# A change to a kernel

A Trainium2 kernel in Tile. Each change is traced through the code before it is run; then its result is given, and at the end why.

## The reference

~~~python
import numpy as np
def setup_inputs():
    n_experts, capacity, hidden, expert_hidden = 8, 256, 512, 2048
    return {
        "x": np.random.randn(n_experts, capacity, hidden).astype(np.float32),
        "w1": np.random.randn(n_experts, hidden, expert_hidden).astype(np.float32),
        "w2": np.random.randn(n_experts, expert_hidden, hidden).astype(np.float32),
        "b1": np.random.randn(n_experts, expert_hidden).astype(np.float32),
        "b2": np.random.randn(n_experts, hidden).astype(np.float32),
    }
def reference(x: np.ndarray, w1: np.ndarray, w2: np.ndarray,
              b1: np.ndarray, b2: np.ndarray) -> np.ndarray:
    h = np.matmul(x, w1) + b1[:, np.newaxis, :]
    h = np.maximum(h, 0)
    return (np.matmul(h, w2) + b2[:, np.newaxis, :]).astype(np.float32)
import numpy as _np_drawn
_drawn = setup_inputs
def setup_inputs():
    _np_drawn.random.seed(5911908)
    return _drawn()
~~~

## The kernel

This version passes the check below.

~~~python
from contextlib import ExitStack
import concourse.bass as bass
import concourse.tile as tile
from concourse import bass_utils, mybir
from concourse._compat import with_exitstack
@with_exitstack
def kernel_body(
    ctx: ExitStack,
    tc: tile.TileContext,
    x: bass.AP,
    w1: bass.AP,
    w2: bass.AP,
    b1: bass.AP,
    b2: bass.AP,
    out: bass.AP,
):
    nc = tc.nc
    fp32 = mybir.dt.float32
    fp16 = mybir.dt.float16
    relu_of = mybir.ActivationFunctionType.Relu
    E, T, H = x.shape
    M = w1.shape[2]
    P = 128
    nTB = T // P
    nKC = H // P
    nJ = M // P
    B = 32
    nB = P // B
    LAG = 3
    NW = 3
    NX = 4
    NH = LAG + 1
    NPH = 4
    GROUPS = {0: 4, 4: 2}
    GROUP_OF = {f + i: (f, n) for f, n in GROUPS.items() for i in range(n)}
    FIRST = {0: 1, 1: 1, 2: 2, 4: 4}
    X_OF = {f + i: (f, n, i) for f, n in FIRST.items() for i in range(n)}
    HALVED = (E - 2, E - 1)
    CUT = nJ // 2
    nQ = 2
    QJ = nJ // nQ
    ENDS = nTB * nQ
    def sb(name, shape, dt=fp16):
        return nc.alloc_sbuf_tensor(name, shape, dt).ap()
    w1_f = sb("w1sb", [P, NW * nKC * M + nJ])
    w1_sb = w1_f[:, 0 : NW * nKC * M].rearrange("p (n kc m) -> p n kc m", n=NW, kc=nKC)
    w2_sb = sb("w2sb", [P, NW, nJ, H])
    hT = sb("hTsb", [P, NH, nJ, T])
    xT = sb("xTsb", [P, NX, nKC, T])
    x16 = {f: sb(f"x16_{f}", [P, n * nTB, H]) for f, n in FIRST.items()}
    grouped = {f: sb(f"outg{f}", [P, n * nTB, H], fp32) for f, n in GROUPS.items()}
    pair = [sb(f"pair{i}", [P, nTB, H], fp32) for i in range(2)]
    b2_sb = sb("b2sb", [1, E * H])
    b1_rows = sb("b1rows", [E * nB, M // nB], fp32)
    b1T = sb("b1T", [P, nJ * B + nB - 1], fp32)
    ident = sb("ident", [P, P])
    ones1 = sb("ones1", [1, P])
    steps = hT[:, NH - 1, 0 : B * B // T, :].rearrange("p a (n c) -> p (a n) c", c=B)
    steps_turned = hT[:, NH - 1, B * B // T : 2 * B * B // T, :].rearrange(
        "p a (n c) -> p (a n) c", c=B)
    ph = [nc.alloc_psum_tensor(f"ph{i}", [P, 512], fp32).ap() for i in range(NPH)]
    po = nc.alloc_psum_tensor("po", [P, 2, nTB, 512], fp32).ap()
    def sem(name):
        return nc.alloc_semaphore(name)
    s_xg = {f: sem(f"s_xg{f}") for f in FIRST}
    s_w1 = [sem(f"s_w1_{e}") for e in range(E)]
    s_w2 = {(e, h): sem(f"s_w2_{e}_{h}") for e in range(E) for h in range(2 if e in HALVED else 1)}
    s_b1 = sem("s_b1")
    s_b2 = sem("s_b2")
    s_out = {e: sem(f"s_out{e}") for e in (0, 4, E - 2)}
    memsets = sem("memsets")
    turned_steps = sem("turned_steps")
    made_ident = sem("made_ident")
    cast = sem("cast")
    halves = sem("halves")
    pt_full = sem("pt_full")
    xT_full = sem("xT_full")
    b1T_full = sem("b1T_full")
    w1_in = sem("w1_in")
    w2_in = sem("w2_in")
    ph_full = sem("ph_full")
    ph_free = sem("ph_free")
    po_full = sem("po_full")
    po_free_a = sem("po_free_a")
    po_free_d = sem("po_free_d")
    def rows_of(e):
        return P // GROUP_OF[e][1] if e in GROUP_OF else P
    def x_rows(e):
        return FIRST[X_OF[e][0]] * nTB
    def relu(e, j):
        rows = rows_of(e)
        R = x_rows(e)
        to, columns = hT[:, e % NH, j, :], ph[j % NPH][:, 0:T]
        if T // rows > R:
            m = T // rows // R
            to = to.rearrange("p (m r i) -> p m r i", m=m, r=R)
            columns = columns.rearrange("p (r i m) -> p m r i", r=R, m=m)
        else:
            m = R // (T // rows)
            to = to.rearrange("p (r i m) -> p r i m", m=m, i=rows // m)
            columns = columns.rearrange("p (m r i) -> p r i m", m=m, i=rows // m)
        at = j * B + e * nB + nB - 1
        return nc.scalar.activation(
            out=to, in_=columns, func=relu_of, bias=b1T[:, at : at + 1], scale=1.0)
    def result(e):
        if e in GROUP_OF:
            first, n = GROUP_OF[e]
            return grouped[first], (e - first) * (P // n), P // n, n
        return pair[e - (E - 2)], 0, P, 1
    def evict(e, tb, k, copy):
        t, at, rows, split = result(e)
        return copy(
            out=t[at : at + rows, tb * split + k, :],
            in_=po[k * rows : (k + 1) * rows, e % 2, tb, 0:H])
    def pieces(e, tb, on_scalar):
        split = result(e)[3]
        lo = min(2, split) if e == 0 and tb == 0 else (split if tb else 0)
        return range(0, lo) if on_scalar else range(lo, split)
    def out_of(first, n):
        return out[first : first + n].rearrange("e (p r) h -> (e p) r h", r=n * nTB)
    x32 = {e: pair[e] for e in range(2)}
    x32[2] = grouped[0][:, 0 : FIRST[2] * nTB, :]
    def x_of(first):
        n = FIRST[first]
        return x[first : first + n].rearrange("e (p r) h -> (e p) r h", r=n * nTB)
    def run_sync():
        s = nc.sync
        for first in (0, 1, 2):
            s.dma_start(out=x32[first], in_=x_of(first)).then_inc(s_xg[first], 16)
            if first == 1:
                s.dma_start(
                    out=b1_rows, in_=b1.rearrange("e (b i) -> (e b) i", b=nB)).then_inc(s_b1, 16)
        for step in range(E + LAG):
            if step < E:
                s.wait_ge(s_w1[step], 16)
                s.sem_inc(w1_in, 1)
            if step >= LAG:
                e = step - LAG
                for h in range(2):
                    if (e, h) in s_w2:
                        s.wait_ge(s_w2[e, h], 16)
                    s.sem_inc(w2_in, nQ // 2)
                    if e == E - 1 and h == 0:
                        s.wait_ge(po_free_a, E)
                        s.wait_ge(po_free_d, E)
                        s.dma_start(out=out_of(E - 2, 1), in_=pair[0]).then_inc(s_out[E - 2], 16)
    def run_gpsimd():
        g = nc.gpsimd
        def load_w1(e):
            if e >= NW:
                g.wait_ge(ph_full, nJ * (e - NW + 1))
            g.dma_start(
                out=w1_sb[:, e % NW], in_=w1[e].rearrange("(p kc) m -> p kc m", kc=nKC)
            ).then_inc(s_w1[e], 16)
        def load_w2(e):
            if e >= NW:
                g.wait_ge(po_full, ENDS * (e - NW + 1))
            src = w2[e].rearrange("(p j) h -> p j h", j=nJ)
            cuts = (0, CUT, nJ) if e in HALVED else (0, nJ)
            for h, (lo, hi) in enumerate(zip(cuts, cuts[1:])):
                g.dma_start(
                    out=w2_sb[:, e % NW, lo:hi], in_=src[:, lo:hi]).then_inc(s_w2[e, h], 16)
        load_w1(0)
        g.dma_start(
            out=b2_sb, in_=b2.rearrange("e h -> (e h)").rearrange("(o f) -> o f", o=1)
        ).then_inc(s_b2, 16)
        g.memset(steps, 0.0).then_inc(memsets, 1)
        g.memset(ident, 0.0).then_inc(memsets, 1)
        g.memset(ones1, 1.0).then_inc(memsets, 1)
        g.wait_ge(memsets, 1)
        g.memset(steps.rearrange("p n c -> p (n c)")[:, :: B + 1], 1.0).then_inc(memsets, 1)
        for step in range(1, E + LAG):
            if step < E:
                if step == 4:
                    g.dma_start(out=x16[step], in_=x_of(step)).then_inc(s_xg[step], 16)
                load_w1(step)
            if step >= LAG:
                load_w2(step - LAG)
        g.wait_ge(s_w2[E - 1, 0], 16)
        for first in sorted(GROUPS, reverse=True):
            done = 1 + first + GROUPS[first]
            g.wait_ge(po_free_a, done)
            g.wait_ge(po_free_d, done)
            g.dma_start(out=out_of(first, GROUPS[first]), in_=grouped[first]).then_inc(
                s_out[first], 16)
    def run_scalar():
        a = nc.scalar
        a.sem_inc(ph_free, NPH)
        a.sem_inc(po_free_a, 1)
        a.wait_ge(turned_steps, 1)
        a.wait_ge(memsets, 4)
        for b in range(nB):
            part = slice(b * B, (b + 1) * B)
            ins = a.copy(out=ident[part, part], in_=steps_turned[part, :, 0])
        ins.then_inc(made_ident, 1)
        a.wait_ge(s_xg[2], 16)
        a.copy(out=x16[2], in_=x32[2]).then_inc(cast, 1)
        a.wait_ge(b1T_full, 1)
        for step in range(E + LAG):
            if step < E:
                for j in range(nJ):
                    a.wait_ge(ph_full, nJ * step + j + 1)
                    if j == 0 and step >= NH:
                        a.wait_ge(po_full, ENDS * (step - NH + 1))
                    relu(step, j).then_inc(ph_free, 1)
            if step >= LAG:
                e = step - LAG
                todo = [(tb, k) for tb in range(nTB) for k in pieces(e, tb, True)]
                for n, (tb, k) in enumerate(todo):
                    a.wait_ge(po_full, ENDS * (e + 1) - 1 + tb)
                    if e == E - 1 or e == E - 2:
                        a.wait_ge(halves, 2)
                    ins = evict(e, tb, k, a.copy)
                ins.then_inc(po_free_a, 1)
    def run_vector():
        v = nc.vector
        v.sem_inc(po_free_d, 1)
        v.wait_ge(memsets, 4)
        v.transpose(out=steps_turned, in_=steps).then_inc(turned_steps, 1)
        for e in range(2):
            v.wait_ge(s_xg[e], 16)
            v.tensor_copy(out=x16[e], in_=x32[e]).then_inc(halves, 1)
        for e in range(2):
            v.wait_ge(pt_full, e + 1)
            v.tensor_copy(
                out=xT[:, e],
                in_=ph[2 + e].bitcast(fp16).rearrange("p (kc t) -> p kc t", kc=nKC),
            ).then_inc(xT_full, 1)
        v.wait_ge(s_b1, 16)
        for b in range(nB):
            ins = v.transpose(
                out=b1T[b * B : (b + 1) * B, nB - 1 - b : nB - 1 - b + nJ * B],
                in_=b1_rows.rearrange("r (i j) -> r j i", j=nJ))
        ins.then_inc(b1T_full, 1)
        def turn(e):
            first, n, at = X_OF[e]
            R, wide = n * nTB, P // n
            if at == 0:
                v.wait_ge(*((cast, 1) if first == 2 else (s_xg[first], 16)))
            if e >= NX:
                v.wait_ge(ph_full, nJ * (e - NX + 1))
            to = xT[:, e % NX].rearrange("p kc (r i) -> p kc r i", r=R)
            for half in range(wide // B):
                p0 = at * wide + half * B
                for b in range(nB):
                    src = x16[first][p0 : p0 + B, :, b * (H // nB) : (b + 1) * (H // nB)]
                    ins = v.transpose(
                        out=to[b * B : (b + 1) * B, :, :, half * B : (half + 1) * B],
                        in_=src.rearrange("p r (i kc) -> p kc r i", kc=nKC))
            ins.then_inc(xT_full, 1)
        turn(2)
        turn(3)
        for e in range(E):
            if e + NX < E:
                turn(e + NX)
            todo = [(tb, k) for tb in range(nTB) for k in pieces(e, tb, False)]
            for tb, k in todo:
                v.wait_ge(po_full, ENDS * (e + 1) - 1 + tb)
                ins = evict(e, tb, k, v.tensor_copy)
            ins.then_inc(po_free_d, 1)
    def run_tensor():
        t = nc.tensor
        t.wait_ge(made_ident, 1)
        for e in range(2):
            t.wait_ge(halves, e + 1)
            pt = ph[2 + e].bitcast(fp16).rearrange("p (kc r i) -> p kc r i", kc=nKC, r=nTB)
            for r in range(nTB):
                rows = x16[e][:, r, :].rearrange("p (i kc) -> p kc i", kc=nKC)
                for kc in range(nKC):
                    ins = t.transpose(out=pt[:, kc, r, :], in_=rows[:, kc, :], identity=ident)
            ins.then_inc(pt_full, 1)
        t.wait_ge(xT_full, 2)
        t.wait_ge(memsets, 4)
        t.wait_ge(s_b2, 16)
        mult, mod, least = (getattr(mybir.AluOpType, n) for n in ("mult", "python_mod", "min"))
        xT_f = xT.rearrange("p n kc t -> p (n kc t)")
        w2_f = w2_sb.rearrange("p n j h -> p (n j h)")
        hT_f = hT.rearrange("p n j t -> p (n j t)")
        po_f = po.rearrange("p n tb h -> p (n tb h)")
        names = ("due", "w1_at", "x_at", "due2", "w2_at", "h_at", "o_at", "b_at", "next_e", "all_h", "next_s")
        due, w1_at, x_at, due2, w2_at, h_at, o_at, b_at, next_e, all_h, next_s = (
            t.alloc_register(n) for n in names)
        t.reg_mov(x_at, 0)
        for r in (w1_at, due2, w2_at, h_at, o_at, b_at, next_e):
            t.reg_add(r, x_at, 0)
        t.reg_add(due, x_at, 2)
        t.reg_add(next_s, x_at, 1)
        def val(r, top, low=0):
            return t.snap(r, min_val=low, max_val=top)
        def turn_over(r, by, size):
            t.reg_add(r, r, by)
            t.reg_alu(r, r, size, mod)
        def ahead(*aps, weights=False):
            t.keepalive_nop([t.lower_ap(ap, for_matmul_weights=weights) for ap in aps])
        def w1_cols(at, i, kc):
            return w1_f[:, bass.ds(at + (kc * M + i), M)].rearrange(
                "p (q j) -> p q j", j=nJ)[:, :, 0]
        with t.Fori(0, E + LAG) as s:
            with t.If(s < E):
                turn = val(next_s, E, 1)
                t.wait_ge(w1_in, turn)
                t.wait_ge(xT_full, turn)
                t.reg_add(next_s, next_s, 1)
                x_e = val(x_at, (NX - 1) * nKC * T)
                x_cols = [xT_f[:, bass.ds(x_e + kc * T, T)] for kc in range(nKC)]
                ahead(*x_cols[0:2])
                ahead(*x_cols[2:4])
                with t.Fori(0, nJ // NPH):
                    w1_j = val(w1_at, (NW - 1) * nKC * M + nJ - NPH)
                    for i in range(NPH):
                        if i % 2 == 0:
                            t.wait_ge(ph_free, val(due, E * nJ, 1))
                        for kc in range(nKC):
                            if kc % 2 == 0:
                                ahead(w1_cols(w1_j, i, kc), w1_cols(w1_j, i, kc + 1), weights=True)
                            if i % 2 == 1 and kc == nKC - 1:
                                t.reg_add(due, due, 2)
                            ins = t.matmul(
                                out=ph[i][:, 0:T],
                                lhsT=w1_cols(w1_j, i, kc),
                                rhs=x_cols[kc],
                                start=(kc == 0),
                                stop=(kc == nKC - 1),
                            )
                        ins.then_inc(ph_full, 1)
                    t.reg_add(w1_at, w1_at, NPH)
                turn_over(w1_at, nKC * M - nJ, NW * nKC * M)
                turn_over(x_at, nKC * T, NX * nKC * T)
            with t.If(s >= LAG):
                o = val(o_at, nTB * 512)
                b_e = val(b_at, (E - 1) * H)
                for tb in range(nTB):
                    t.matmul(
                        out=po_f[:, bass.ds(o + tb * 512, H)],
                        lhsT=ones1,
                        rhs=b2_sb[0:1, bass.ds(b_e, H)],
                        start=True,
                        stop=False,
                        skip_group_check=True,
                    )
                with t.Fori(0, nQ):
                    t.reg_add(due2, due2, 1)
                    t.wait_ge(w2_in, val(due2, nQ * E, 1))
                    w_e = val(w2_at, (NW * nJ - QJ) * H)
                    h_e = val(h_at, (NH * nJ - QJ) * T)
                    for tb in range(nTB):
                        for j in range(QJ):
                            ins = t.matmul(
                                out=po_f[:, bass.ds(o + tb * 512, H)],
                                lhsT=hT_f[:, bass.ds(h_e + (j * T + tb * P), P)],
                                rhs=w2_f[:, bass.ds(w_e + j * H, H)],
                                start=False,
                                stop=(j == QJ - 1),
                                skip_group_check=True,
                            )
                        ins.then_inc(po_full, 1)
                    turn_over(w2_at, QJ * H, NW * nJ * H)
                    turn_over(h_at, QJ * T, NH * nJ * T)
                turn_over(o_at, nTB * 512, 2 * nTB * 512)
                t.reg_add(b_at, b_at, H)
                t.reg_add(next_e, next_e, 1)
                t.reg_alu(all_h, next_e, nJ, mult)
                t.reg_add(all_h, all_h, nJ + NPH)
                t.reg_alu(all_h, all_h, E * nJ + NPH, least)
                done, turned = val(next_e, E, 1), val(all_h, E * nJ + NPH, 1)
                t.wait_ge(po_free_a, done)
                t.wait_ge(po_free_d, done)
                t.wait_ge(ph_free, turned)
    with tc.tile_critical(sync_engine=mybir.EngineType.SP, no_gpsimd_drain=True):
        run_gpsimd()
        run_sync()
        run_scalar()
        run_vector()
        run_tensor()
        nc.sync.wait_ge(po_free_a, 1 + E)
        nc.sync.wait_ge(po_free_d, 1 + E)
    last = tc.keep_in_program_order(nc.sync.dma_start(out=out_of(E - 1, 1), in_=pair[1]))
    with tc.issue_after(last.ins):
        landed = nc.sync.alloc_register("landed")
        nc.sync.reg_mov(landed, 16)
        whole = nc.sync.snap(landed, min_val=1, max_val=16)
        for done in s_out.values():
            nc.sync.wait_ge(done, whole)
        nc.sync.sem_inc(memsets, 1)
_INS = ['x', 'w1', 'w2', 'b1', 'b2']
_OUTS = [((8, 256, 512), 'float32')]
def kernel(**inputs):
    import numpy as _np
    import concourse.bacc as _bacc
    import concourse.tile as _tile
    from concourse import mybir as _mybir
    from concourse.bass_utils import run_bass_kernel_spmd as _run
    nc = _bacc.Bacc("TRN2", target_bir_lowering=False, num_devices=1)
    arrays, args = {}, []
    for name in _INS:
        a = _np.ascontiguousarray(inputs[name])
        if a.dtype.kind in "iu":
            a = a.astype(_np.int64)
        arrays[f"in_{name}_dram"] = a
        args.append(nc.dram_tensor(f"in_{name}_dram", a.shape, _mybir.dt.from_np(a.dtype), kind="ExternalInput").ap())
    for i, (shape, dtype) in enumerate(_OUTS):
        dt = _mybir.dt.from_np(_np.dtype(dtype))
        args.append(nc.dram_tensor(f"out_{i}_dram", shape, dt, kind="ExternalOutput").ap())
    with _tile.TileContext(nc) as tc:
        kernel_body(tc, *args)
    r = _run(nc, [arrays], core_ids=[0])
    got = tuple(r.results[0][f"out_{i}_dram"] for i in range(len(_OUTS)))
    return got[0]
~~~

## The check

Each version is built for the chip and then run in the instruction-level simulator with its race detector on. The run must end, and the outputs must be finite and agree with the reference within bounds. A version can fail by a data race, a semaphore race, a deadlock, NaN or inf, wrong values, a read of memory that it has not written, or a refusal by the build. The simulator fills memory that was never written with NaN and refuses most reads of bytes that still belong to an earlier tile. Tile gives a tile its slot at its first write; tiles of one tag take their slots in the order in which the code first writes them, while other ready work may be reordered; a deadlock over slots is found when the kernel is built.

## Change 1, to the kernel above

~~~diff
--- before.py
+++ after.py
@@ -42,16 +42,20 @@
     ENDS = nTB * nQ
     def sb(name, shape, dt=fp16):
         return nc.alloc_sbuf_tensor(name, shape, dt).ap()
+    def sb_twice(name, shape):
+        at = nc.sbuf_base
+        sb(f"{name}_room", shape, fp32)
+        return [nc.alloc_sbuf_tensor_at(name, shape, fp32, offset=at).ap() for _ in range(2)]
     w1_f = sb("w1sb", [P, NW * nKC * M + nJ])
     w1_sb = w1_f[:, 0 : NW * nKC * M].rearrange("p (n kc m) -> p n kc m", n=NW, kc=nKC)
     w2_sb = sb("w2sb", [P, NW, nJ, H])
     hT = sb("hTsb", [P, NH, nJ, T])
     xT = sb("xTsb", [P, NX, nKC, T])
     x16 = {f: sb(f"x16_{f}", [P, n * nTB, H]) for f, n in FIRST.items()}
-    grouped = {f: sb(f"outg{f}", [P, n * nTB, H], fp32) for f, n in GROUPS.items()}
-    pair = [sb(f"pair{i}", [P, nTB, H], fp32) for i in range(2)]
+    grouped = {f: sb_twice(f"outg{f}", [P, n * nTB, H]) for f, n in GROUPS.items()}
+    pair = [sb_twice(f"pair{i}", [P, nTB, H]) for i in range(2)]
     b2_sb = sb("b2sb", [1, E * H])
-    b1_rows = sb("b1rows", [E * nB, M // nB], fp32)
+    b1_rows, b1_rows_early = sb_twice("b1rows", [E * nB, M // nB])
     b1T = sb("b1T", [P, nJ * B + nB - 1], fp32)
     ident = sb("ident", [P, P])
     ones1 = sb("ones1", [1, P])
@@ -105,8 +109,8 @@
     def result(e):
         if e in GROUP_OF:
             first, n = GROUP_OF[e]
-            return grouped[first], (e - first) * (P // n), P // n, n
-        return pair[e - (E - 2)], 0, P, 1
+            return grouped[first][0], (e - first) * (P // n), P // n, n
+        return pair[e - (E - 2)][0], 0, P, 1
     def evict(e, tb, k, copy):
         t, at, rows, split = result(e)
         return copy(
@@ -118,18 +122,13 @@
         return range(0, lo) if on_scalar else range(lo, split)
     def out_of(first, n):
         return out[first : first + n].rearrange("e (p r) h -> (e p) r h", r=n * nTB)
-    x32 = {e: pair[e] for e in range(2)}
-    x32[2] = grouped[0][:, 0 : FIRST[2] * nTB, :]
+    x32 = {e: pair[e][0] for e in range(2)}
+    x32[2] = grouped[0][0][:, 0 : FIRST[2] * nTB, :]
     def x_of(first):
         n = FIRST[first]
         return x[first : first + n].rearrange("e (p r) h -> (e p) r h", r=n * nTB)
     def run_sync():
         s = nc.sync
-        for first in (0, 1, 2):
-            s.dma_start(out=x32[first], in_=x_of(first)).then_inc(s_xg[first], 16)
-            if first == 1:
-                s.dma_start(
-                    out=b1_rows, in_=b1.rearrange("e (b i) -> (e b) i", b=nB)).then_inc(s_b1, 16)
         for step in range(E + LAG):
             if step < E:
                 s.wait_ge(s_w1[step], 16)
@@ -143,7 +142,7 @@
                     if e == E - 1 and h == 0:
                         s.wait_ge(po_free_a, E)
                         s.wait_ge(po_free_d, E)
-                        s.dma_start(out=out_of(E - 2, 1), in_=pair[0]).then_inc(s_out[E - 2], 16)
+                        s.dma_start(out=out_of(E - 2, 1), in_=pair[0][0]).then_inc(s_out[E - 2], 16)
     def run_gpsimd():
         g = nc.gpsimd
         def load_w1(e):
@@ -181,7 +180,7 @@
             done = 1 + first + GROUPS[first]
             g.wait_ge(po_free_a, done)
             g.wait_ge(po_free_d, done)
-            g.dma_start(out=out_of(first, GROUPS[first]), in_=grouped[first]).then_inc(
+            g.dma_start(out=out_of(first, GROUPS[first]), in_=grouped[first][0]).then_inc(
                 s_out[first], 16)
     def run_scalar():
         a = nc.scalar
@@ -366,7 +365,15 @@
                 t.wait_ge(po_free_a, done)
                 t.wait_ge(po_free_d, done)
                 t.wait_ge(ph_free, turned)
-    with tc.tile_critical(sync_engine=mybir.EngineType.SP, no_gpsimd_drain=True):
+    def early(out, in_, landed):
+        load = tc.keep_in_program_order(nc.sync.dma_start(out=out, in_=in_))
+        load.then_inc(landed, 16)
+        tc.no_tile_sem_insts.add(load.ins.name)
+    for first in (0, 1):
+        early(pair[first][1], x_of(first), s_xg[first])
+    early(b1_rows_early, b1.rearrange("e (b i) -> (e b) i", b=nB), s_b1)
+    early(grouped[0][1][:, 0 : FIRST[2] * nTB, :], x_of(2), s_xg[2])
+    with tc.tile_critical(sync_engine=mybir.EngineType.Pool, no_gpsimd_drain=True):
         run_gpsimd()
         run_sync()
         run_scalar()
@@ -374,7 +381,7 @@
         run_tensor()
         nc.sync.wait_ge(po_free_a, 1 + E)
         nc.sync.wait_ge(po_free_d, 1 + E)
-    last = tc.keep_in_program_order(nc.sync.dma_start(out=out_of(E - 1, 1), in_=pair[1]))
+    last = tc.keep_in_program_order(nc.sync.dma_start(out=out_of(E - 1, 1), in_=pair[1][0]))
     with tc.issue_after(last.ins):
         landed = nc.sync.alloc_register("landed")
         nc.sync.reg_mov(landed, 16)
~~~

### Trace

1. Hunks in order.
- Hunk 1 adds `sb_twice`: it reads `nc.sbuf_base`, allocates an fp32 `_room` tensor and returns two tensors at `offset=at`. `grouped`, `pair` and `b1_rows` become pairs of names over one range. Shapes are unchanged.
- Hunk 2: `result` returns name `[0]`.
- Hunk 3: `x32` uses names `[0]`. The four loads on `s_xg[0..2]` and `s_b1` leave `run_sync`.
- Hunks 4 and 5: the stores of `pair[0]` and `grouped[first]` read name `[0]`.
- Hunk 6 adds `early`: four sync DMAs before the critical section, writing names `[1]` and incrementing `s_xg[0]`, `s_xg[1]`, `s_b1`, `s_xg[2]` by 16. `sync_engine` goes from SP to Pool.
- Hunk 7: the last store reads `pair[1][0]`.

2. Space and addresses. Each `_room` tensor has the shape and dtype of the tensor it replaces, so the total stays as it was. Bytes per partition: `w1_f` 49184, `w2_sb` 49152, `hT` 32768, `xT` 8192, `x16` 16384, `grouped` 24576, `pair` 8192, `b2_sb` 8192, `b1_rows` 2048, `b1T` 2060, `ident` and `ones1` 512. The sum is 201260, about 11.5 KiB under 208 KiB. `at` is read before `sb(f"{name}_room", ...)`, so both names start where the free space began. The sizes up to `b2_sb` are all multiples of 32 bytes, so `at` is aligned for fp32. The definitions of `sbuf_base` and `alloc_sbuf_tensor_at` are not printed; the code uses both names as the room's bytes.

3. Do the early loads fill the bytes that the readers read?
- `early(pair[first][1], x_of(first), ...)`: n = 1, r = 2, source [128, 2, 512], equal to `[P, nTB, H]`.
- `early(b1_rows_early, ...)`: source (8·4, 512) = [32, 512], equal to `[E * nB, M // nB]`.
- `early(grouped[0][1][:, 0 : 4, :], x_of(2), ...)`: n = 2, r = 4, source [128, 4, 512], the same slice as `x32[2]`.
All four are fp32 to fp32 with no cast, which is legal on the sync queue. The Trainium skill, DMA: Bandwidth & Descriptors, ties casting and accumulating DMAs to GpSimd, and these four loads are neither.

4. Who writes those bytes under name `[0]` before the first read? Nobody does. `v.tensor_copy(out=x16[e], in_=x32[e])` reads `pair[e][0]`, `a.copy(out=x16[2], in_=x32[2])` reads `grouped[0][0]`, and `v.transpose(... in_=b1_rows.rearrange(...))` reads `b1_rows`, while the DMAs wrote names `[1]`. The two names share `offset=at`, so on the machine the bytes are the loaded data. These are fixed allocations and not pool tiles, so no slot changes owner. Whether the simulator tracks written bytes by address or by tensor name for tensors placed this way is not shown by any printed line. By address the reads find loaded data; by name they would be refused or read NaN. This stays open as a risk.

5. Ordering of the three kinds of read. The removed block contained no waits, only increments, and each increment reappears in `load.then_inc(landed, 16)`.
- Vector: `v.wait_ge(s_xg[e], 16)` precedes the copy for e = 0 and e = 1.
- Scalar: `a.wait_ge(s_xg[2], 16)` precedes the cast.
- Vector: `v.wait_ge(s_b1, 16)` precedes the four `b1T` transposes.
Each of these semaphores has exactly one DMA, going 0 to 16. The same skill page states that only the full 16 means all data landed, and each wait asks for 16. The four loads go to disjoint ranges, so their completion order does not matter. No second increment can satisfy any of these waits. `s_xg[4]` is still raised by the GpSimd load at `step == 4` alone.

6. Can an early increment be lost or unordered at the section's entry? `tc.no_tile_sem_insts.add(load.ins.name)` takes the loads out of Tile's own semaphores, and names `[1]`, placed with the same `name` argument as names `[0]`, are not touched inside the section, so Tile draws no edge from them. The loads can still be in flight when the engines enter. The printed code has no clear of `s_xg` or `s_b1`; they come from `nc.alloc_semaphore` and only count up, and `wait_ge` holds whether the increment lands before or after entry. The entry code of `tile_critical` is not printed. The loads are traced ahead of the section; issued there, they wait on nothing in it, and no cycle forms through them.

7. Do later writes under name `[0]` overtake the early DMA writes or their reads?
- `pair[0][0]` is written by `evict` at e = 6 and `pair[1][0]` at e = 7. Vector's writes follow its own reads, with `halves` waited on by the tensor engine and `po_full` waited on by vector in between. Scalar waits `a.wait_ge(halves, 2)` for e = 6 and 7. `halves` reaches 2 only after both copies, which followed `s_xg[0]` and `s_xg[1]` at 16.
- `grouped[0][0]` is first written at e = 0. Scalar has itself waited `s_xg[2]`, and before its first eviction it waits `po_full`, which the tensor engine raises after waiting for the `xT_full` of vector's `turn(2)`, itself behind `cast`. Vector runs `turn(2)` first, where `at == 0` and `first == 2` give `v.wait_ge(cast, 1)`. That line places every vector eviction after the cast and after the DMA.
- `b1_rows` is never rewritten, and `grouped[4]` has no early load.

8. Neighbours on the sync queue. After the four loads, `run_sync` starts at step 0 with `s.wait_ge(s_w1[0], 16)`, raised by GpSimd's `load_w1(0)`, which has no wait for e < 3. At step 3 it waits `s_w2[0, 0]`; at step 10, e = 7, h = 0, it waits `po_free_a` and `po_free_d` at 8, reached after e = 6 (1 + 7), then stores `pair[0][0]`. These counts are untouched.

9. Section exit with `sync_engine` on Pool. The last store reads `pair[1][0]` after `nc.sync.wait_ge(po_free_a, 1 + E)` and `nc.sync.wait_ge(po_free_d, 1 + E)` on the issuing engine, both 9 after e = 7. GpSimd's last waits are `s_w2[7, 0]` and `po_free` at 7 and at 5, all reached. The three `s_out` waits at 16 follow on sync, and each has one DMA: e = 4 and e = 0 from GpSimd, e = 6 from sync. How Pool leads entry and exit together with `no_gpsimd_drain=True` is not printed, and the Trainium skill does not say. The printed waits alone order every access in steps 5 and 7.

10. Weighing. No printed line gives a race, a lost count or a cycle. The riskiest new access is `v.tensor_copy(out=x16[e], in_=x32[e])`, which reads under name `[0]` bytes written under name `[1]`; the shared `offset=at` makes them the same bytes and `v.wait_ge(s_xg[e], 16)` orders the read. The remaining risks rank as follows: written-byte tracking by name, then a semaphore complaint at entry or exit from the move to Pool, then a build refusal of the overlapping tensors. None follows from a printed line, so the forecast is a pass.

Verdict before the run: it passes the check (chance of passing: 66 in 100).

### Result

The version read memory that it had not written, or went out of bounds.

~~~text
RuntimeError: Attempt to read data for sbuf tensor pair0_59 (id: 21) accessed memory that's potentially conflicting with
  - pair0_60 (line 48, id: 22)
~~~

## Trying a fix

Step 4 left this open and step 10 ranked it first: bytes loaded under `pair[0][1]`, likely pair0_60 (id 22), are read under `pair[0][0]`, likely pair0_59 (id 21). Line 48 is the return of `sb_twice`. Load and reader need one name, `grouped[0]` and `b1_rows` included, ordered visibly to Tile.

~~~diff
--- before.py
+++ after.py
@@ -44,7 +44,5 @@
         return nc.alloc_sbuf_tensor(name, shape, dt).ap()
     def sb_twice(name, shape):
-        at = nc.sbuf_base
-        sb(f"{name}_room", shape, fp32)
-        return [nc.alloc_sbuf_tensor_at(name, shape, fp32, offset=at).ap() for _ in range(2)]
+        return [sb(name, shape, fp32)] * 2
     w1_f = sb("w1sb", [P, NW * nKC * M + nJ])
     w1_sb = w1_f[:, 0 : NW * nKC * M].rearrange("p (n kc m) -> p n kc m", n=NW, kc=nKC)
@@ -367,11 +365,10 @@
                 t.wait_ge(ph_free, turned)
     def early(out, in_, landed):
-        load = tc.keep_in_program_order(nc.sync.dma_start(out=out, in_=in_))
-        load.then_inc(landed, 16)
-        tc.no_tile_sem_insts.add(load.ins.name)
-    for first in (0, 1):
-        early(pair[first][1], x_of(first), s_xg[first])
-    early(b1_rows_early, b1.rearrange("e (b i) -> (e b) i", b=nB), s_b1)
-    early(grouped[0][1][:, 0 : FIRST[2] * nTB, :], x_of(2), s_xg[2])
+        nc.sync.dma_start(out=out, in_=in_).then_inc(landed, 16)
+    with tc.tile_critical(sync_engine=mybir.EngineType.SP, no_gpsimd_drain=True):
+        for first in (0, 1):
+            early(pair[first][1], x_of(first), s_xg[first])
+        early(b1_rows_early, b1.rearrange("e (b i) -> (e b) i", b=nB), s_b1)
+        early(grouped[0][1][:, 0 : FIRST[2] * nTB, :], x_of(2), s_xg[2])
     with tc.tile_critical(sync_engine=mybir.EngineType.Pool, no_gpsimd_drain=True):
         run_gpsimd()
~~~

Both list entries now hold one tensor, so every read names the owner of its bytes, and the space total is unchanged. The small section still issues the four loads ahead of the main one; shared tensors let Tile order the two sections, while the waits on `s_xg` and `s_b1` cover landing. The remaining risk is the unprinted entry and exit code for two successive sections, the second led by Pool. No printed count changes, so a pass is more likely than not. Chance of passing: 77 in 100.

The patched version passed the check.

The run confirms that one tensor name for load and reader removes the refusal; it was not run on a chip. The loads still precede the main section, now in a section of their own. On the bytes themselves the patch changes nothing that a chip would see: the two names already covered one range and the semaphore waits are the same, so giving them one name only quiets the check. No run tested that section alone. "ordered visibly to Tile" bears on the order of the two sections; the waits on `s_xg` and `s_b1` already order the reads. `sb_twice` now only lists one tensor twice.

## Why change 1 failed

The rule is read from the message, since the check's wording speaks only of an earlier tile: most reads under one tensor's name of bytes last written under another's are refused, fixed allocations included. The message names the two conflicting tensors; that the early load's write under the second name set off the conflict is inferred from the code. In the original kernel the copy was accepted because its load wrote `out=x32[first]`, the name it reads.

By the printed lines only the checker objects: both names cover the same bytes, and `v.wait_ge(s_xg[e], 16)` precedes the read.

The trace in hindsight. Step 4 reached the place: "Who writes those bytes under name `[0]` before the first read? Nobody does." It left the point open as a risk, but played it down with "These are fixed allocations and not pool tiles, so no slot changes owner." That leaned, unchecked, on the refusal covering pool tiles only, which the check's wording does not settle.

Step 10 ranked this risk first, yet answered it only with `offset=at` and `v.wait_ge(s_xg[e], 16)`. Those settle address and order, not ownership, so they did not support the forecast of a pass. It was true that no printed line gave the rule, but that was no ground for a pass.

The byte sum of step 2 (201260) and the semaphore counts of steps 5, 8 and 9 hold. The second risk named, `sync_engine` on Pool, also stands in the patched version, which passed, and the build had accepted the overlapping tensors.

To carry over. When a change places two tensor names over the same SBUF bytes, check that each read uses the name that last wrote those bytes. A semaphore wait orders the access but does not stop the simulator refusing a read across names, for fixed allocations as for pool tiles.
